# A change to a kernel

A Trainium2 kernel in Tile. Each change is traced through the code before it is run; then its result is given, and at the end why.

## The inputs

From the reference program:

~~~python
D_MODEL = 1024
BATCH = 1
SEQ = 256
DEPTH = 1
CONV_DIM = D_MODEL
CONV_WIDTH = 31
GMLP_DIM = D_MODEL
GMLP_HEADS = 8
GMLP_HEAD_DIM = GMLP_DIM // GMLP_HEADS
CHUNK = 128
N_EXPERTS = 32
TOP_K = 4
D_EXPERT = D_MODEL
SWIGLU_ALPHA = 1.702
SWIGLU_LIMIT = 7.0
MOE_BLOCK = 256
LN_EPS = 1e-5
DEEPNORM_ALPHA = (2.0 * DEPTH) ** 0.25
DEEPNORM_BETA = (8.0 * DEPTH) ** -0.25
N_MOD = 6
IN_WIDTHS = (CONV_DIM, CONV_DIM, GMLP_DIM, GMLP_DIM, D_MODEL, D_MODEL)
IN_DIM = sum(IN_WIDTHS)
IN_SPLITS = tuple(int(s) for s in np.cumsum(IN_WIDTHS)[:-1])
kernel_name = "conformer_gmlp_moe_deepnorm_block"
_first_inputs = setup_inputs
_narrow_inputs = setup_inputs
~~~

The reference program's inputs, by name, type and shape:

~~~text
x: float32 [1, 256, 1024]
c: float32 [1, 1024]
w_ada: float32 [1, 1024, 6144]
b_ada: float32 [1, 6144]
w_in: float32 [1, 1024, 6144]
b_in: float32 [1, 6144]
conv_w: float32 [1, 31, 1024]
conv_b: float32 [1, 1024]
ln_a_g: float32 [1, 1024]
ln_a_b: float32 [1, 1024]
w_pa: float32 [1, 1024, 1024]
b_pa: float32 [1, 1024]
ln_v_g: float32 [1, 1024]
ln_v_b: float32 [1, 1024]
w_s: float32 [1, 8, 128, 128]
b_s: float32 [1, 8, 128]
w_pb: float32 [1, 1024, 1024]
b_pb: float32 [1, 1024]
w_out: float32 [1, 1024, 1024]
b_out: float32 [1, 1024]
post1_g: float32 [1, 1024]
post1_b: float32 [1, 1024]
w_router: float32 [1, 1024, 32]
b_router: float32 [1, 32]
w_up: float32 [1, 32, 1024, 2048]
b_up: float32 [1, 32, 2048]
w_down: float32 [1, 32, 1024, 1024]
b_down: float32 [1, 32, 1024]
post2_g: float32 [1, 1024]
post2_b: float32 [1, 1024]
~~~

## The kernel

This version passes the check below. Parts that the changes do not touch are left out, as marked.

~~~python
from contextlib import ExitStack
import concourse.bass as bass
import concourse.tile as tile
from concourse import mybir
from concourse._compat import with_exitstack
F32 = mybir.dt.float32
F32R = mybir.dt.float32r
BF16 = mybir.dt.bfloat16
I32 = mybir.dt.int32
U32 = mybir.dt.uint32
AF = mybir.ActivationFunctionType
ALU = mybir.AluOpType
AX = mybir.AxisListType
ET = mybir.EngineType
PSUM = bass.MemoryType.PSUM
P = 128
D = 1024
T = 256
KC = D // P
NE = 32
TAPS = 31
EPS = 1e-5
ALPHA = 2.0 ** 0.25
LIMIT = 7.0
SWISH = 1.702
UNITS = 20
NRAW = 4
BIAS_AT = 12
NRING = 12
XRING = 4
HALVES = (0,)
WO_WORK = 5
MORE = (4, 4, 4, 1, 5, 4)
TAPS_AT = {14: 1, 15: 1, 36: 5, 29: 0, 23: 4, 45: 4}
WO_MODS = 1
PB_WORK = (2, 2, 2, 3, 4, 3)
STATS_AT = (4, 4, 5, 6, 7, 9)
POOL_TILES = (0, 2, 4, 6)
TAPS_PER_STEP = (3, 3, 3, 2, 3, 4, 5, 4)
DBG = None
@with_exitstack
def tile_decoder_block(ctx: ExitStack, tc: tile.TileContext,
                       x, c, w_ada, b_ada, w_in, b_in, conv_w, conv_b, ln_a_g, ln_a_b, w_pa, b_pa,
                       ln_v_g, ln_v_b, w_s, b_s, w_pb, b_pb, w_out, b_out, post1_g, post1_b,
                       w_router, b_router, w_up, b_up, w_down, b_down, post2_g, post2_b, out):
    nc = tc.nc
    V, S, G, PE = nc.vector, nc.scalar, nc.gpsimd, nc.tensor
    cst = ctx.enter_context(tc.tile_pool(name="cst", bufs=1))
    wp = ctx.enter_context(tc.tile_pool(name="wp", bufs=UNITS))
    psz = ctx.enter_context(tc.tile_pool(name="psz", bufs=4, space=PSUM))
    pst = ctx.enter_context(tc.tile_pool(name="pst", bufs=2, space=PSUM))
    psy = ctx.enter_context(tc.tile_pool(name="psy", bufs=2, space=PSUM))
    p1 = tc.tile_pool(name="p1", bufs=1)
    pp1 = p1.__enter__()
    ctx.enter_context(tc.manual_schedule(engines={ET.PE, ET.SP}))
    in_order = tc.manual_schedule(engines={ET.Activation, ET.DVE, ET.Pool})
    in_order.__enter__()
    def dbg(name, ap):
        if DBG is not None:
            DBG(nc, name, ap)
    def unit(name, dtype=F32):
        return wp.tile([P, 2048], dtype, tag="w", name=name)
    def unit_kt(name, dtype=F32):
        return unit(name, dtype).rearrange("p (k t) -> p k t", k=KC)
    def unit_jd(name, dtype=F32):
        return unit(name, dtype).rearrange("p (j d) -> p j d", j=2)
    def kt(t):
        return t.rearrange("p (k t) -> p k t", k=KC)
    def jd(t):
        return t.rearrange("p (j d) -> p j d", j=2)
    def hilo(name):
        return [unit_kt(name + "h", F32R), unit_kt(name + "l", F32R)]
    def ztile(name):
        return psz.tile([P, 512], F32, tag="z", name=name)
    def ttile(name):
        return pst.tile([P, 512], F32, tag="t", name=name)
    def ytile(name):
        return psy.tile([P, 512], F32, tag="y", name=name)
# ... lines 79 to 81 left out
    acc = unit_kt("acc")
    raws = [unit_kt(f"raw{i}") for i in range(NRAW)]
    hls = [hilo(f"hl{i}") for i in range(2)]
    hT = cT = hilo("hT")
    gT = mT = hilo("gT")
# ... lines 87 to 96 left out
    def raw_of(i):
        return start_raws[i] if i < 8 else raws[i % NRAW]
    released = set()
    def fetch():
        while taken[1] < len(plan):
            i = taken[1]
            last = i - NRAW if i >= 8 + NRAW else i % NRAW if i > 7 else None
            if last is not None and last not in released:
                return
            w, col0 = plan[i]
            nc.sync.dma_start(raw_of(i), w[0].rearrange("(k p) n -> p k n", p=P)[:, :, col0:col0 + T])
            taken[1] += 1
    def take(w, col0):
        i = taken[0]
        assert i < taken[1] and plan[i][1] == col0 and plan[i][0].tensor.name == w.tensor.name, (i, col0)
        taken[0] += 1
        return i
    def release(i):
        released.add(i)
        fetch()
    rows = pp1.tile([P, 4, P], F32, name="rows")
    V.memset(rows, 0.0)
    def row_load(dst0, src, i=0):
        n = src.shape[-1] // P
        nc.sync.dma_start(rows[dst0:dst0 + n, i, :], src.rearrange("o (r q) -> (o r) q", q=P))
    crow = pp1.tile([KC, P], F32, name="crow")
    nc.sync.dma_start(crow, c.rearrange("o (r q) -> (o r) q", q=P))
    nc.sync.dma_start(xt, x[0].rearrange("(j p) d -> p j d", p=P))
    row_load(0, b_ada, 3)
    row_load(0, b_in)
    row_load(48, conv_b)
# ... lines 128 to 130 left out
    row_load(80, b_pb)
    nc.sync.dma_start(rows[:124, 1:3, :],
                conv_w[0].rearrange("w (c q) -> (w c) q", q=P).rearrange("(h r) q -> r h q", h=2))
    fetch()
    def bcast_row(src, name):
        t = pp1.tile([P, D], F32, tag="bc", name=name, bufs=3)
        nc.sync.dma_start(t, src.to_broadcast([P, D]))
        return t
    zp = pp1.tile([P, KC * (T + TAPS - 1)], F32, name="zp")
# ... lines 140 to 143 left out
    gate1 = pp1.tile([P, D], F32, name="gate1")
    ident = cst.tile([P, P], F32, name="ident")
    G.memset(ident, 0.0)
    G.affine_select(out=ident, in_=ident, compare_op=ALU.not_equal, fill=1.0, base=0,
                    pattern=[[-1, P]], channel_multiplier=1)
    ones = cst.tile([P, 1], F32, name="ones")
    V.memset(ones, 1.0)
    esel = cst.tile([P, NE], F32, name="esel")
    V.tensor_reduce(esel, ident.rearrange("p (g e) -> p e g", e=NE), axis=AX.X, op=ALU.add)
    gsel = esel[:, 0:1]
    iota = cst.tile([P, P], F32, name="iota")
    G.iota(iota, pattern=[[1, P]], base=0, channel_multiplier=0, allow_small_or_imprecise_dtypes=True)
    iotap = cst.tile([P, 1], F32, name="iotap")
    G.iota(iotap, pattern=[[0, 1]], base=0, channel_multiplier=1, allow_small_or_imprecise_dtypes=True)
    fg, bg, pg, late = [], [], [], []
    def run_late():
        while late:
            late.pop(0)()
    def work(n, p=0):
        for i in range(n):
            for q in (fg, bg, fg, pg):
                if q:
                    q.pop(0)()
        for _ in range(min(MORE[p // 8] if p < 48 else 0, len(fg))):
            fg.pop(0)()
    def rsqrt_ops(y, v, t):
        yi = y.bitcast(I32)
        ops = [lambda: V.tensor_scalar(v, v, 0.5, 0.5 * EPS, op0=ALU.mult, op1=ALU.add),
               lambda: V.tensor_scalar(yi, v.bitcast(I32), -0.5, 0x5EF759DF - 2 ** 31, op0=ALU.mult, op1=ALU.add)]
        for _ in range(3):
            if v.shape[-1] == 1:
                ops += [lambda: V.scalar_tensor_tensor(t, y, v, y, op0=ALU.mult, op1=ALU.mult)]
            else:
                ops += [lambda: V.tensor_tensor(t, y, y, ALU.mult), lambda: V.tensor_tensor(t, t, v, ALU.mult)]
            ops += [lambda: V.scalar_tensor_tensor(y, t, 1.5, y, op0=ALU.subtract, op1=ALU.mult)]
        return ops
    def ln_ops(src, name):
        st = cst.tile([P, 2, 6], F32, tag="lnst", name=name + "st", bufs=2)
        mv = cst.tile([P, 4], F32, tag="lnmv", name=name + "mv", bufs=4)
        ops = [lambda q=q: V.bn_stats(st[:, q, :], src[:, q * 512:(q + 1) * 512]) for q in range(2)]
        ops += [lambda: V.bn_aggr(mv[:, 0:2], st)]
        return ops + rsqrt_ops(mv[:, 2:3], mv[:, 1:2], mv[:, 3:4]), mv[:, 0:1], mv[:, 2:3]
    def affine_parts(dst, src, g, b, name):
        ops, mu, rs = ln_ops(src, name)
        hs = [slice(q * 512, (q + 1) * 512) for q in range(2)]
        return ops[:3], ops[3:], [
            lambda q=q: V.scalar_tensor_tensor(dst[:, q], src[:, q], mu, g[:, q], op0=ALU.subtract, op1=ALU.mult)
            for q in hs], [
            lambda q=q: V.scalar_tensor_tensor(dst[:, q], dst[:, q], rs, b[:, q], op0=ALU.mult, op1=ALU.add) for q in hs]
    def weave(a, b):
        out = []
        for i in range(max(len(a), len(b))):
            out += a[i:i + 1] + b[i:i + 1]
        return out
    def affine_ops(dst, src, g, b, name):
        stats, chain, first, second = affine_parts(dst, src, g, b, name)
        return stats + weave(chain, [lambda: None] + first) + second
    def run(ops):
        for f in ops:
            if f:
                f()
    def flush():
        run(fg)
        fg.clear()
    def both(a, b):
        for f, g in zip(a, b):
            f()
            g()
    def transpose(dst, src):
        PE.transpose(dst, src, ident[:src.shape[0], :src.shape[0]])
    def split_into(dst, k, full):
        S.activation(dst[0][:, k, :], full, AF.Copy)
        late.append(lambda: V.tensor_tensor(dst[1][:, k, :], full, dst[0][:, k, :], ALU.subtract))
    pr = pp1.tile([P, 4, P], F32, name="pr")
    cond = cst.tile([P, KC], F32, name="cond")
    modc = cst.tile([P, 16], F32, name="modc")
    def mod_rows(h):
        unit_no = take(w_ada, h * T)
        w = raw_of(unit_no)
        ps = ytile(f"psmod{h}")
        for kk in range(2):
            for g in range(4):
                k = g * 2 + kk
                PE.matmul(ps[g * 32:(g + 1) * 32, :T], cond[:, k:k + 1].to_broadcast([P, 32]),
                          w[:, k, :], start=kk == 0, stop=kk == 1)
        release(unit_no)
        r = pp1.tile([P, T], F32, tag="modr", name=f"modr{h}", bufs=3)
        return r, lambda: S.activation(r, ps[:, :T], AF.Copy)
    def mod_col(h, r):
        tp = ttile(f"tpmod{h}")
        for q in range(2):
            PE.matmul(tp[:, q:q + 1], r[:, q * P:(q + 1) * P], gsel, start=True, stop=True)
        V.scalar_tensor_tensor(modc[:, h * 2:(h + 1) * 2], tp[:, 0:2], 1.0 if h >= 4 else 0.0,
                               pr[:, 3, h * 2:(h + 1) * 2], op0=ALU.add, op1=ALU.add)
    parts = []
    done = {}
    nsplit = [0, None]
    def need(w, col0, n=1):
        ids = []
        for i in range(n):
            ids.append(len(parts))
            parts.append((w, col0 + i * P))
        return ids
    def split_upto(n):
        while nsplit[0] <= min(n, len(parts) - 1):
            i = nsplit[0]
            nsplit[0] += 1
            w, col0 = parts[i]
            if i % 2 == 0:
                nsplit[1] = take(w, col0)
            cs = slice(i % 2 * P, (i % 2 + 1) * P)
            hl = hl_of(i)
            raw = raw_of(nsplit[1])
            S.activation(hl[0][:, :, cs], raw[:, :, cs], AF.Copy)
            def low(i=i, raw=raw, cs=cs, hl=hl, no=nsplit[1]):
                V.tensor_tensor(hl[1][:, :, cs], raw[:, :, cs], hl[0][:, :, cs], ALU.subtract)
                if i % 2:
                    release(no)
            late.append(low)
    special = {}
    def hl_of(i):
        return special.get(i // 2) or hls[i // 2 % 2]
    def mm3(ps, a, b, parts=(0, 1)):
        for part in parts:
            for k in range(part * KC // 2, (part + 1) * KC // 2):
                PE.matmul(ps, a[0][k], b[0][k], start=k == 0, stop=False)
                PE.matmul(ps, a[0][k], b[1][k], start=False, stop=False)
            for k in range(part * KC // 2, (part + 1) * KC // 2):
                PE.matmul(ps, a[1][k], b[0][k], start=False, stop=k == KC - 1)
    def ksl(a, lo, hi):
        return [a[:, k, lo:hi] for k in range(KC)]
    steps = []
    def dense_cm(w, col0, actT, emit, name, halves=False):
        tiles = {}
        def mm(ch, part, parts=(0, 1)):
            if 0 in parts:
                tiles[ch] = ztile(f"{name}p{ch}")
            ps = tiles[ch]
            c0 = part % 2 * P
            mm3(ps[:, :T], [ksl(a, c0, c0 + P) for a in hl_of(part)], [ksl(a, 0, T) for a in actT], parts)
            return (lambda: emit(ch, ps[:, :T])) if 1 in parts else None
        if halves:
            return [(ids[0] if q == 0 else None, lambda ch=ch, p=ids[0], q=q: mm(ch, p, (q,)))
                    for ch, ids in ((ch, need(w, col0 + ch * P)) for ch in range(8)) for q in range(2)]
        return [(ids[0], lambda ch=ch, p=ids[0]: mm(ch, p))
                for ch, ids in ((ch, need(w, col0 + ch * P)) for ch in range(8))]
    def dense_tm(w, col0, actT, emit, name):
        def mm(u, j, part):
            ps = ztile(f"{name}p{u}{j}")
            mm3(ps[:, :T], [ksl(a, j * P, (j + 1) * P) for a in actT], [ksl(a, 0, T) for a in hl_of(part)])
            return lambda: emit(j, u, ps[:, :T])
        out = []
        for u in range(4):
            ids = need(w, col0 + u * T, 2)
            out += [(ids[1], lambda u=u, j=j, p=ids[0]: mm(u, j, p)) for j in range(2)]
        return out
    def run_steps(steps):
        after = None
        for i, (p, f) in enumerate(steps):
            if p is not None:
                split_upto(p)
                run_late()
                split_upto(lookahead(steps, i))
            ev = f()
            if after:
                after()
            after = ev
            if p is not None:
                work(TAPS_AT.get(p, TAPS_PER_STEP[p // 8]) if p < 50 else PB_WORK[p - 50] if p < 56 else 1 if p < 64 else WO_WORK, p)
                run_late()
        if after:
            after()
        run_late()
    def conv_tap(w, k):
        i = w * KC + k
        return pr[:, 1 + i // 124, i % 124:i % 124 + 1]
    def tap(k, w):
        if w == 0:
            V.tensor_scalar(acc[:, k, :], zpv[:, k, 0:T], conv_tap(0, k), pr[:, 0, 48 + k:49 + k],
                            op0=ALU.mult, op1=ALU.add)
        else:
            V.scalar_tensor_tensor(acc[:, k, :], zpv[:, k, w:w + T], conv_tap(w, k), acc[:, k, :],
                                   op0=ALU.mult, op1=ALU.add)
    def pool_tap(k, w):
        if w == 0:
            S.activation(acc[:, k, :], zpv[:, k, 0:T], AF.Identity, scale=conv_tap(0, k), bias=pr[:, 0, 48 + k:49 + k])
        else:
            t = pp1.tile([P, T], F32, tag="ptap", name=f"pt{k}_{w}", bufs=3)
            S.activation(t, zpv[:, k, w:w + T], AF.Copy, scale=conv_tap(w, k))
            G.tensor_tensor(acc[:, k, :], acc[:, k, :], t, ALU.add)
    def emit_gate(ch, ps):
        S.activation(sg[:, ch, :], ps, AF.Sigmoid, bias=pr[:, 0, 8 + ch:9 + ch])
    def emit_val(ch, ps):
        V.scalar_tensor_tensor(zpv[:, ch, TAPS - 1:], ps, pr[:, 0, ch:ch + 1], sg[:, ch, :],
                               op0=ALU.add, op1=ALU.mult)
        for w in range(TAPS):
            if ch in POOL_TILES:
                pg.append(lambda k=ch, w=w: pool_tap(k, w))
            else:
                bg.append(lambda k=ch, w=w: tap(k, w))
    def emit_v(j, u, ps):
        V.tensor_tensor(vt[:, j, u * T:(u + 1) * T], ps, row_bc["bv"][:, u * T:(u + 1) * T], ALU.add)
        late.append(lambda: S.activation(vt[:, j, u * T:(u + 1) * T], vt[:, j, u * T:(u + 1) * T], AF.Gelu))
    def emit_u(ch, ps):
        S.activation(uT[:, ch, :], ps, AF.Gelu, bias=pr[:, 0, 16 + ch:17 + ch])
    def queue_lnv():
        ops = [affine_ops(vt[:, j, :], vt[:, j, :], row_bc["lvg"], row_bc["lvb"], f"lnv{j}") for j in range(2)]
        for p in zip(*ops):
            fg.extend(p)
    def prep_ws():
        G.affine_select(out=ws_raw, in_=ws_raw, compare_op=ALU.is_ge, fill=0.0, base=0,
                        pattern=[[0, 8], [-1, P]], channel_multiplier=1)
    def ws_T(hh):
        tp = ttile(f"tpws{hh}")
        for q in range(4):
            transpose(tp[:, q * P:(q + 1) * P], ws_raw[:, hh * 4 + q, :])
        return lambda: S.activation(wT[:, hh * 4:(hh + 1) * 4, :], tp.rearrange("p (h t) -> p h t", h=4), AF.Copy)
    def mix(h):
        tp = ttile(f"tpmix{h}")
        for j in range(2):
            PE.matmul(tp[:, j * P:(j + 1) * P], vt[:, j, h * P:(h + 1) * P], wT[:, h, :], start=True, stop=True)
        def ev():
            gf = pp1.tile([P, T], F32, tag="chk", name=f"gf{h}", bufs=2)
            V.tensor_tensor(gf.rearrange("p (j t) -> p j t", j=2), tp[:, :T].rearrange("p (j t) -> p j t", j=2),
                            bs[:, h:h + 1, :].to_broadcast([P, 2, P]), ALU.add)
            V.tensor_tensor(gf, gf, uT[:, h, :], ALU.mult)
            split_into(gT, h, gf)
        return ev
    mods = [(dst[:, q * T:(q + 1) * T], 8 + i * 4 + q)
            for i, dst in enumerate((gate1, shift2, scale2, gate2)) for q in range(4)]
    pend = []
    def mod_a():
        dst, h = mods.pop(0)
        r, ev = mod_rows(h)
        pend.append((dst, h, r))
        p = h % 4 * 32
        def with_bias():
            ev()
            G.tensor_tensor(r[p:p + 1, :], r[p:p + 1, :], bada[p:p + 1, h // 4 - 2, :], ALU.add)
        return with_bias
    def mod_b():
        dst, h, r = pend.pop(0)
        ps = ytile(f"psbc{h}")
        PE.matmul(ps[:, :T], gsel.to_broadcast([P, P]), r, start=True, stop=True)
        return lambda: S.activation(dst, ps[:, :T], AF.Copy)
    def emit_sig(dst, col):
        return lambda ch, ps: S.activation(dst[:, ch, :], ps, AF.Sigmoid, bias=pr[:, 0, col + ch:col + ch + 1])
    def emit_pb(ch, ps):
        V.scalar_tensor_tensor(sgB[:, ch, :], ps, pr[:, 0, 80 + ch:81 + ch], sgB[:, ch, :], op0=ALU.add, op1=ALU.mult)
    def emit_pa(ch, ps):
        V.scalar_tensor_tensor(sgA[:, ch, :], ps, pr[:, 0, 72 + ch:73 + ch], sgA[:, ch, :], op0=ALU.add, op1=ALU.mult)
        V.tensor_tensor(sgA[:, ch, :], sgA[:, ch, :], sgB[:, ch, :], ALU.add)
        split_into(mT, ch, sgA[:, ch, :])
    row_bc = {}
    wr = U_e[:, D:D + KC * NE].rearrange("p (k e) -> p k e", k=KC)
    br = cst.tile([P, NE], F32, name="br")
    gf0 = cst.tile([P, 1], F32, name="gf0")
    e0i = cst.tile([1, 1], I32, name="e0i")
    kbase = cst.tile([P, 2], F32, name="kbase")
    tabf = cst.tile([1, 40], F32, name="tabf")
    onesb = cst.tile([P, 1], BF16, name="onesb")
    bada = pp1.tile([P, 4, T], F32, name="bada")
    def loads_v():
        nc.sync.dma_start(bada[0:P:32, :, :], b_ada[:, 2 * D:].rearrange("o (i g t) -> (o g) i t", i=4, g=4))
        nc.sync.dma_start(br, b_router.to_broadcast([P, NE]))
        row_bc.update(bv=bcast_row(b_in[:, 3 * D:4 * D], "bv"), lvg=bcast_row(ln_v_g, "lvg"),
                      lvb=bcast_row(ln_v_b, "lvb"))
        nc.sync.dma_start(bs.rearrange("p h t -> p (h t)"), b_s.rearrange("o h t -> o (h t)").to_broadcast([P, D]))
    def loads_out():
        row_bc.update(bout=bcast_row(b_out, "bout"), p1g=bcast_row(post1_g, "p1g"), p1b=bcast_row(post1_b, "p1b"))
    def first_expert():
        V.memset(onesb, 1.0)
        V.memset(tabf[:, 36:40], 0.0)
        g8 = cst.tile([P, 8], F32, name="g8")
        gi = cst.tile([P, 8], U32, name="gi")
        V.max(g8, br)
        V.max_index(gi, g8, br)
        V.tensor_copy(gf0, gi[:, 0:1])
        V.tensor_copy(e0i, gi[0:1, 0:1])
        V.tensor_scalar(kbase[:, 0:1], gf0, iotap, 65536.0, op0=ALU.is_equal, op1=ALU.mult)
        V.tensor_tensor(kbase[:, 0:1], kbase[:, 0:1], iotap, ALU.subtract)
    ag = dense_cm(w_in, D, hT, emit_gate, "ag")
    av = dense_cm(w_in, 0, hT, emit_val, "av")
    vv = dense_tm(w_in, 3 * D, hT, emit_v, "v")
    uu = dense_cm(w_in, 2 * D, hT, emit_u, "u")
    gb = dense_cm(w_in, 5 * D, hT, emit_sig(sgB, 40), "gb")
    ga = dense_cm(w_in, 4 * D, hT, emit_sig(sgA, 32), "ga")
    pb = dense_cm(w_pb, 0, gT, emit_pb, "pb", True)
    pa = dense_cm(w_pa, 0, cT, emit_pa, "pa")
    def pads():
        G.memset(zpv[:, :, 0:TAPS - 1], 0.0)
    seq = ag[:1] + [(None, loads_v)] + ag[1:2] + [(None, lambda: ws_T(0))] + ag[2:4] + [(None, lambda: ws_T(1))] + ag[4:]
    seq += [(None, first_expert)]
    seq += [(None, pads)] + av + vv + [(None, queue_lnv)] + uu
    seq += [(None, flush), (None, loads_out)]
    def mod_at(ch):
        return [[(None, mod_a)], [(None, mod_b)]][ch % 2]
    for ch in range(8):
        seq += [(None, lambda h=ch: mix(h)), gb[ch]] + mod_at(ch)
    for ch in range(8):
        seq += [ga[ch]] + mod_at(ch)
    cm = cst.tile([P, 2, 3], F32, name="cm")
    def chan_sum(src, name):
        ps = ytile(name)
        for kk in range(2):
            for g in range(4):
                PE.matmul(ps[g * 32:(g + 1) * 32, :T], ones.to_broadcast([P, 32]), src[:, g * 2 + kk, :], start=kk == 0, stop=kk == 1)
        csum = pp1.tile([P, T], F32, tag="modr", name=name + "s", bufs=3)
        return csum, lambda: S.activation(csum, ps[:, :T], AF.Copy, scale=-1.0 / D if src is acc else 1.0 / D)
    def to_rows(col, name):
        ps = ytile(name)
        for j in range(2):
            PE.matmul(ps[:, j * P:(j + 1) * P], col[:, j:j + 1].to_broadcast([P, P]), ident, start=True, stop=True)
        return ps[:, :T]
    def conv_done():
        while bg or pg:
            work(1)
    sums = {}
    def conv_mean1():
        sums["mean"], ev = chan_sum(acc, "psmu")
        return ev
    def conv_mean2():
        ps = ytile("psmub")
        PE.matmul(ps[:, :T], gsel.to_broadcast([P, P]), sums["mean"], start=True, stop=True)
        def ev():
            for k in range(KC):
                V.tensor_tensor(acc[:, k, :], acc[:, k, :], ps[:, :T], ALU.add)
                S.activation(sq[:, k, :], acc[:, k, :], AF.Square)
        return ev
    def conv_var0():
        sums["var"], ev = chan_sum(sq, "psvar")
        return ev
    def conv_var1():
        ps = ytile("psvarc")
        for j in range(2):
            PE.matmul(ps[:, j:j + 1], sums["var"][:, j * P:(j + 1) * P], gsel, start=True, stop=True)
        def ev():
            V.tensor_copy(cm[:, :, 0], ps[:, 0:2])
            run(rsqrt_ops(cm[:, :, 1], cm[:, :, 0], cm[:, :, 2]))
        return ev
    def conv_var2():
        ps = to_rows(cm[:, :, 1], "psvarb")
        def ev():
            S.activation(rsw, ps, AF.Copy)
            for k in range(KC):
                fg.append(lambda k=k: conv_a(k))
                if k:
                    fg.append(lambda k=k - 1: conv_b_(k))
            fg.append(lambda: conv_b_(KC - 1))
        return ev
    def conv_a(k):
        V.scalar_tensor_tensor(acc[:, k, :], acc[:, k, :], pr[:, 0, 56 + k:57 + k], rsw, op0=ALU.mult, op1=ALU.mult)
        S.activation(sq[:, k, :], acc[:, k, :], AF.Sigmoid, bias=pr[:, 0, 64 + k:65 + k])
    def conv_b_(k):
        V.scalar_tensor_tensor(acc[:, k, :], acc[:, k, :], pr[:, 0, 64 + k:65 + k], sq[:, k, :],
                               op0=ALU.add, op1=ALU.mult)
        split_into(cT, k, acc[:, k, :])
    def pre_pa():
        nc.sync.dma_start(wr, w_router[0].rearrange("(p k) e -> p k e", p=P))
        flush()
        bout = row_bc["bout"]
        for j in range(2):
            fg.append(lambda j=j: V.scalar_tensor_tensor(xt[:, j, :], xt[:, j, :], ALPHA, bout,
                                                         op0=ALU.mult, op1=ALU.add))
        fg.append(lambda: V.tensor_scalar(scale2, scale2, 1.0, None, op0=ALU.add))
    def gated_bias():
        fg.append(lambda: V.tensor_tensor(row_bc["bout"], row_bc["bout"], gate1, ALU.mult))
    seq += [(None, gated_bias)]
    stats = [conv_done, conv_mean1, conv_mean2, conv_var0, conv_var1, conv_var2]
    for ch in range(8):
        for q in range(2):
            seq += [pb[ch * 2 + q]] + [(None, f) for f, at in zip(stats, STATS_AT) if at == ch * 2 + q]
        seq += mod_at(ch)
    seq += [(None, pre_pa)]
    seq += pa + [(None, mod_a)] * WO_MODS
    wo = need(w_out, 0, 8)
    special.update({wo[2] // 2: hilo("wo3"), wo[4] // 2: hls[1], wo[6] // 2: hT})
    wops = {}
    held, held2 = [], []
    def ln2_apart(nmu, rs):
        for n in range(2):
            o = h2[:, 0, n * 512:(n + 1) * 512]
            S.activation(o, xt[:, 0, n * 512:(n + 1) * 512], AF.Identity, bias=nmu)
            S.activation(o, o, AF.Copy, scale=rs)
            G.tensor_tensor(o, o, scale2[:, n * 512:(n + 1) * 512], ALU.mult)
            G.tensor_tensor(o, o, shift2[:, n * 512:(n + 1) * 512], ALU.add)
    def wo_step(j, n, u):
        if u == 0:
            wops[n] = ztile(f"wop{j}{n}")
        ps = wops[n]
        mm3(ps[:, u * T:(u + 1) * T], [ksl(a, j * P, (j + 1) * P) for a in mT],
            [ksl(a, 0, T) for a in hl_of(wo[n * 4 + u * 2])])
        def ev():
            cols = slice(n * 512, (n + 1) * 512)
            if n == 0:
                wops["ln"] = affine_parts(xt[:, j, :], xt[:, j, :], row_bc["p1g"], row_bc["p1b"], f"lnp{j}")
            stats, chain, first, second = wops["ln"]
            res = [lambda: V.tensor_tensor(yo[n], ps, gate1[:, cols], ALU.mult),
                   lambda: V.tensor_tensor(xt[:, j, cols], yo[n], xt[:, j, cols], ALU.add), stats[n]]
            if n == 0:
                run(weave(held, res))
                held.clear()
                return
            run(weave(res, held2[:2]) + stats[2:] + weave(chain, held2[2:] + first) + second)
            if j == 0:
                ops, mu, rs = ln_ops(xt[:, 0, :], "ln20")
                run(ops[:3])
                held.extend(ops[3:] + [lambda: V.tensor_scalar(mu, mu, -1.0, None, op0=ALU.mult), lambda: ln2_apart(mu, rs)])
                held2.clear()
                return
            stats, chain, first, second = affine_parts(h2[:, j, :], xt[:, j, :], scale2, shift2, f"ln2{j}")
            run(stats)
            held.extend(chain)
            held2[:] = first + second
        return ev if u else None
    seq += [(wo[n * 4 + u * 2 + 1] if j == 0 else wo[7], lambda j=j, n=n, u=u: wo_step(j, n, u))
            for j in range(2) for n in range(2) for u in range(2)]
    seq += [(None, f) for f in [mod_a] * (3 - WO_MODS) + [mod_b, mod_a, mod_b]]
    seq_ln = [(None, f) for f in [mod_b]*2]
    def lookahead(seq, i):
        lim = [q for q, _ in seq[i:] if q is not None][:3]
        return max(seq[i][0], min(lim[-1], seq[i][0] + (2 if seq[i][0] < 63 else 4)))
    upto, nmod = -1, 8
    for i, (p, f) in enumerate(seq + seq_ln):
        if f is mod_a:
            plan.append((w_ada, nmod * T))
            nmod += 1
        elif p is not None:
            while upto < min(lookahead(seq, i), len(parts) - 1):
                upto += 1
                if upto % 2 == 0:
                    plan.append(parts[upto])
    tpc = ttile("tp_c")
    transpose(tpc[:, :KC], crow)
    S.activation(cond, tpc[:, :KC], AF.Sigmoid)
    V.tensor_tensor(cond, cond, tpc[:, :KC], ALU.mult)
    lnx = [ln_ops(xt[:, j, :], f"ln0{j}") for j in range(2)]
    both(lnx[0][0], lnx[1][0])
    for j in range(2):
        V.tensor_scalar(xn[:, j, :], xt[:, j, :], lnx[j][1], lnx[j][2], op0=ALU.subtract, op1=ALU.mult)
    rs_ = {}
    xps = []
    for h in range(9):
        if h > 1:
            if h == 8:
                split_upto(0)
            mod_col(h - 1, rs_[h - 1])
        for k in (2 * (h - 5), 2 * (h - 5) + 1) if h > 4 else ():
            hf = pp1.tile([P, T], F32, tag="chk", name=f"hf{k}", bufs=2)
            V.tensor_scalar(hf, xps[k // 2][:, k % 2 * T:(k % 2 + 1) * T], modc[:, 8 + k:9 + k], modc[:, k:k + 1],
                            op0=ALU.mult, op1=ALU.add)
            split_into(hT, k, hf)
        if h < 8:
            rs_[h], ev = mod_rows(h)
            ev()
        run_late()
        if h == 1:
            tp = ttile("tp_rows")
            for i in range(4):
                transpose(tp[:, i * P:(i + 1) * P], rows[:, i, :])
            V.tensor_copy(pr.rearrange("p a b -> p (a b)"), tp)
            for kp in range(KC // 2):
                xps.append(ztile(f"xps{kp}"))
                for kk in range(2):
                    for j in range(2):
                        k = kp * 2 + kk
                        transpose(xps[kp][:, kk * T + j * P:kk * T + (j + 1) * P], xn[:, j, k * P:(k + 1) * P])
            mod_col(0, rs_[0])
    nc.sync.dma_start(ws_raw, w_s[0].rearrange("h t s -> t h s"))
    prep_ws()
    def reg(i, hi, engs):
        return nc.values_load(tabi[0:1, i:i + 1], min_val=0, max_val=hi, engines=engs)
    def lmax(r, M=256):
        return r * (M // 2 + 1) <= T * 4
    ubs = cst.tile([P, P], F32, name="ubs")
    up_b, count, nub = {}, [0], [0]
    def load_expert(r):
        e = reg(r, NE - 1, [ET.SP]) if r else nc.values_load(e0i, min_val=0, max_val=NE - 1, engines=[ET.SP])
        kw = {} if r == 0 else dict(cond=nact_l > r - 1)
        tiles = []
        def unit(name):
            count[0] += 1
            if r and (count[0] - 1) % (NRING + XRING) >= NRING:
                return wk.tile([P, 2048], F32, tag="w", name=name, bufs=XRING)
            return wp.tile([P, 2048], F32, tag="w", name=name)
        ub = ubs[nub[0] % 2 * 32:][:16, :]
        nub[0] += 1
        nc.sync.dma_start(ub, b_up[0][bass.ds(e, 1)].rearrange("o (c q) -> (o c) q", q=P), **kw)
        up_b[r] = (nub[0] - 1) % 2 * 32, cst.tile([P, 16], F32, tag="ubT", name=f"ubT{r}", bufs=2) if lmax(r) else None
        for h in range(2):
            for q in range(4):
                t = unit(f"u{r}{h}{q}").rearrange("p (k a n) -> p k a n", k=2, a=2)
                nc.sync.dma_start(t.rearrange("p k a n -> p (k a) n"), w_up[0][bass.ds(e, 1)].rearrange(
                    "o (p k) (a n) -> p (o k a) n", p=P, a=2)[:, q * 4:(q + 1) * 4, h * 512:(h + 1) * 512], **kw)
                tiles.append(t)
        for q in range(4):
            t = unit(f"d{r}{q}").rearrange("p (k n) -> p k n", k=2)
            nc.sync.dma_start(t, w_down[0][bass.ds(e, 1), q * T:(q + 1) * T, :].rearrange(
                "o (k p) n -> p (o k) n", p=P), **kw)
            tiles.append(t)
        return tiles
    run_steps(seq)
    flush()
    run_late()
# ... lines 648 to 650 left out
    def h2_T(j, banks):
        for i, tp in enumerate(banks):
            for k in range(4):
                transpose(tp[:, k * P:(k + 1) * P], h2[:, j, i * 4 + k:D:KC])
        return [t.rearrange("p (k t) -> p k t", k=4) for t in banks]
# ... lines 656 to 661 left out
    stage = [[t.rearrange("p k t -> p (k t)")[:, i * D:(i + 1) * D] for t in hls[0]] for i in range(2)]
    def part(i, src, eng):
        hi, lo = [t[:, i % 2 * 512:(i % 2 + 1) * 512] for t in stage[i // 2 % 2]]
        S.activation(hi, src, AF.Copy)
        eng.tensor_tensor(lo, src, hi, ALU.subtract)
        return hi, lo
    def up_srcs(U):
        return [U[k // 2][:, k % 2, a, :] for k in range(KC) for a in range(2)]
    for q in range(2):
        G.tensor_tensor(xl[:, ks2[q], j0], h2T[:, ks2[q], j0], xh[:, ks2[q], j0], ALU.subtract)
    srcs0 = up_srcs(first[0:4])
    early = [part(i, srcs0[i], G) for i in range(4)]
    run_steps(seq_ln)
    p1.__exit__(None, None, None)
    wk = ctx.enter_context(tc.tile_pool(name="wk", bufs=1))
# ... lines 677 to 681 left out
    gsl = wk.tile([P, 1536], F32, name="gsl")
# ... lines 683 to 689 left out
    def parts_ahead(srcs, done=()):
        done = list(done) or [part(i, srcs[i], V) for i in range(3)]
        for i in range(len(srcs)):
            if len(done) <= i + 3 < len(srcs):
                done.append(part(i + 3, srcs[i + 3], V))
            yield done[i]
    def up_parts(U):
        return parts_ahead(up_srcs(U))
    def down_parts(Dt):
        return parts_ahead([Dt[k // 2][:, k % 2, n * 512:(n + 1) * 512] for k in range(KC) for n in range(2)])
# ... lines 700 to 705 left out
    for q in range(2):
        V.tensor_tensor(xl[:, ks2[q], j1], v[q], xh[:, ks2[q], j1], ALU.subtract)
    dbg("x1", xt)
    dbg("h2", h2)
# ... lines 710 to 716 left out
    ew = cst.tile([P, 2, 4], F32, name="ew")
    es = cst.tile([P, 2, 2], F32, name="es")
    wd = cst.tile([P, 2, NE], F32, name="wd")
    oh = aTs[:, 512:512 + 4 * NE].rearrange("p (q e) -> p q e", q=4)
    cnt = cst.tile([NE, 4], F32, name="cnt")
    mkT = lgT[:NE, :]
    cmp = aTs[:NE, 832:832 + NE]
    wR = cst.tile([P, 2, NE], F32, name="wR")
    trow = aTs[:1, 640:768].rearrange("p (q e) -> p q e", q=4)
    tabi = cst.tile([1, 40], I32, name="tabi")
    mR = cst.tile([P, 2, NE], BF16, name="mR")
    pos = cst.tile([P, 2, NE], F32, name="pos")
    gate2w = wk.tile([P, D], F32, name="gate2w")
    S.activation(gate2w, gate2, AF.Copy)
    def top_experts():
# ... lines 732 to 737 left out
        for j in range(2):
            PE.matmul(tb[1][:, j * NE:(j + 1) * NE], lgT[:, j * P:(j + 1) * P], esel, start=True, stop=True)
        V.tensor_tensor(logits, tb[1][:, :2 * NE].rearrange("p (j e) -> p j e", j=2),
                        br[:, None, :].to_broadcast([P, 2, NE]), ALU.add)
        for j in range(2):
            V.max(m8[:, j, :], logits[:, j, :])
            V.max_index(i8[:, j, :], m8[:, j, :], logits[:, j, :])
            V.tensor_scalar(ew[:, j, :], m8[:, j, 0:4], m8[:, j, 0:1], None, op0=ALU.subtract)
            if j == 0:
                yield
# ... lines 748 to 751 left out
        V.reciprocal(es[:, :, 1], es[:, :, 0])
        V.tensor_tensor(ew, ew, es[:, :, 1:2].to_broadcast([P, 2, 4]), ALU.mult)
        for j in range(2):
            yield
# ... lines 756 to 760 left out
    def counts():
        for j in range(2):
            transpose(yb[0][:NE, j * P:(j + 1) * P], wd[:, j, :])
    def counts_v():
        V.tensor_copy(wdT, yb[0][:NE, :T])
        V.tensor_scalar(mkT, wdT, 0.0, None, op0=ALU.is_gt)
        V.tensor_reduce(cnt[:, 0:1], mkT, axis=AX.X, op=ALU.add)
        V.scalar_tensor_tensor(cnt[:, 1:2], cnt[:, 0:1], 64.0, kbase[:NE, 0:1], op0=ALU.mult, op1=ALU.add)
        V.tensor_scalar(tri, iota, iotap, None, op0=ALU.is_gt)
    def ranks():
        PE.matmul(yb[1][:NE, :NE], cnt[:, 1:2].to_broadcast([NE, NE]), ident[:NE, :NE], start=True, stop=True)
    def ranks_v():
        V.tensor_scalar(cmp, yb[1][:NE, :NE], cnt[:, 1:2], None, op0=ALU.is_gt)
        V.tensor_reduce(cnt[:, 2:3], cmp, axis=AX.X, op=ALU.add)
        V.tensor_scalar(perm[:NE, :], iota[:NE, :NE], cnt[:, 2:3], None, op0=ALU.is_equal)
    def tables():
        PE.matmul(tb[0][0:1, :NE], cnt[:, 0:1], perm[:NE, :], start=True, stop=True)
        PE.matmul(tb[0][0:1, NE:2 * NE], iotap[:NE, :], perm[:NE, :], start=True, stop=True)
        for j in range(2):
            PE.matmul(tb[1][:, j * NE:(j + 1) * NE], wdT[:, j * P:(j + 1) * P], perm[:NE, :], start=True, stop=True)
    def tables_v():
        V.tensor_copy(trow[:, 0:2, :], tb[0][0:1, :2 * NE].rearrange("p (a e) -> p a e", a=2))
        V.tensor_copy(tabf[:, 0:NE], trow[:, 1, :])
        for q, lim in enumerate((0.0, 32.0, 64.0, 128.0)):
            V.tensor_scalar(trow[:, 2, 1:], trow[:, 0, 1:], lim, None, op0=ALU.is_gt)
            V.tensor_reduce(tabf[:, 32 + q:33 + q], trow[:, 2, 1:], axis=AX.X, op=ALU.add)
        V.tensor_copy(tabi, tabf)
    def weights_v():
        V.tensor_copy(wR, tb[1][:, :2 * NE].rearrange("p (j e) -> p j e", j=2))
        V.tensor_scalar(mR, wR, 0.0, None, op0=ALU.is_gt)
    def positions():
        pp = yb[1]
        PE.matmul(pp[:, 0:NE], tri, mR[:, 0, :], start=True, stop=True)
        PE.matmul(pp[:, NE:2 * NE], tri, mR[:, 1, :], start=True, stop=False)
        PE.matmul(pp[:, NE:2 * NE], onesb.to_broadcast([P, P]), mR[:, 0, :], start=False, stop=True)
    def positions_v():
        V.tensor_scalar(pos, wR, 0.0, 1000.0, op0=ALU.is_le, op1=ALU.mult)
        V.tensor_tensor(pos, pos, yb[1][:, :2 * NE].rearrange("p (j e) -> p j e", j=2), ALU.add)
    def up_bias(r):
        b = up_b[r][0]
        PE.transpose(yb[0][:, :16], ubs[b:b + 16, :], ident[b:b + 16, b:b + 16])
    def up_bias_v(r):
        V.tensor_copy(up_b[r][1][:, :8], yb[0][:, :8])
        V.tensor_scalar(up_b[r][1][:, 8:], yb[0][:, 8:16], 1.0, None, op0=ALU.add)
    def down_biases(bdn):
# ... lines 806 to 809 left out
        for n in range(2):
            for j in range(2):
                PE.matmul((tb, yb)[n][j], wdT[:, j * P:(j + 1) * P], bdn[:, n * 512:(n + 1) * 512], start=True, stop=True)
        for n in range(2):
            cols = slice(n * 512, (n + 1) * 512)
# ... lines 815 to 820 left out
    def preload():
        t = cst.tile([P, 1], F32, tag="pre", name="pre", bufs=2)
        S.activation(t, gsel, AF.Sigmoid)
    def spread(ops, n):
        return [ops[i:i + n] for i in range(0, len(ops), n)]
    def large_up(banks, ahead, between):
        for i, w in enumerate(ahead):
            if i == KC:
                yield
            k, a = i // 2, i % 2
            for c in range(4):
                o = banks[c][:, a * T:(a + 1) * T]
                ws = [t[:, c * P:(c + 1) * P] for t in w]
                PE.matmul(o, ws[0], xh[:, k, :], start=i == 0, stop=False)
                PE.matmul(o, ws[0], xl[:, k, :], start=False, stop=False)
                PE.matmul(o, ws[1], xh[:, k, :], start=False, stop=i == 2 * KC - 1)
            run(between[i] if i < len(between) else [])
    def large_act(r, h, banks):
        bT = up_b[r][1]
        ops = []
        for i in range(0, 4, 2):
            g, s, l = tmp
            g2, l2 = [t.rearrange("p (c t) -> p c t", c=2) for t in (g, l)]
            cs = slice(h * 4 + i, h * 4 + i + 2)
            def lin(c, src, g2=g2, l2=l2):
                cc, z = h * 4 + c, src
                return [lambda: V.tensor_scalar(g2[:, c % 2], z[:, :T], bT[:, cc:cc + 1], LIMIT,
                                                op0=ALU.add, op1=ALU.min),
                        lambda: V.tensor_scalar(l2[:, c % 2], z[:, T:], bT[:, 8 + cc:9 + cc], LIMIT + 1.0,
                                                op0=ALU.add, op1=ALU.min)]
            ops += lin(i, banks[i]) + lin(i + 1, banks[i + 1]) + [
                lambda g=g, s=s: S.activation(s, g, AF.Sigmoid, scale=SWISH),
                lambda g=g, s=s: V.tensor_tensor(g, g, s, ALU.mult),
                lambda g=g, l=l: V.scalar_tensor_tensor(g, l, 1.0 - LIMIT, g, op0=ALU.max, op1=ALU.mult),
                lambda g2=g2, cs=cs: S.activation(aTh[:, cs, :], g2, AF.Copy),
                lambda g2=g2, cs=cs: V.tensor_tensor(aTl[:, cs, :], g2, aTh[:, cs, :], ALU.subtract)]
        return ops
    def large_down(r, Dt, between):
        for i, w in enumerate(down_parts(Dt)):
# ... lines 860 to 862 left out
            for j in range(2):
                js = slice(j * P, (j + 1) * P)
                o = zb[j * 2 + n]
                PE.matmul(o, aTh[:, k, js], w[0], start=k == 0, stop=False)
                PE.matmul(o, aTh[:, k, js], w[1], start=False, stop=False)
                PE.matmul(o, aTl[:, k, js], w[0], start=False, stop=k == KC - 1)
            run(between[i] if i < len(between) else [])
        for j in range(2):
            for n in range(2):
# ... lines 872 to 875 left out
                if r:
                    V.tensor_tensor(yacc[:, j, cols], yacc[:, j, cols], t, ALU.add)
                else:
                    V.scalar_tensor_tensor(yacc[:, j, cols], xt[:, j, cols], ALPHA, t, op0=ALU.mult, op1=ALU.add)
    def one_hots(r):
        Gt = wk.tile([P, 2, P], F32, tag="G", name=f"G{r}")
        for j in range(2):
            V.tensor_scalar(Gt[:, j, :], iota, pos[:, j, r:r + 1], None, op0=ALU.is_equal)
        return Gt
    def hilo_of(dst, ks, src):
        S.activation(dst[0][:, ks, :], src, AF.Copy)
        V.tensor_tensor(dst[1][:, ks, :], src, dst[0][:, ks, :], ALU.subtract)
    def gather(M, Gt, gT1):
        ng = P // M
        if M == P:
            tps = [t.rearrange("p (k m) -> p k m", k=4) for t in tb]
            for kp in range(2):
# ... lines 893 to 895 left out
                hilo_of((xmh, xml), slice(kp * 4, kp * 4 + 4), tps[kp])
        else:
            nk = KC // ng
            xg = tmp[0][:, :nk * P]
# ... lines 900 to 906 left out
        for j in range(2):
            for g in range(ng):
                PE.matmul(tp[g * M:(g + 1) * M, j * P:(j + 1) * P], Gt[:, j, :M], ident, start=True, stop=True)
        if M < P:
            for k in range(nk):
# ... lines 912 to 915 left out
    def swiglu(g, s, l, zs):
        V.tensor_scalar(g, zs[0], LIMIT, None, op0=ALU.min)
        S.activation(s, g, AF.Sigmoid, scale=SWISH)
        V.tensor_scalar(l, zs[1], LIMIT, -LIMIT, op0=ALU.min, op1=ALU.max)
        V.tensor_tensor(g, g, s, ALU.mult)
        V.scalar_tensor_tensor(l, l, 1.0, g, op0=ALU.add, op1=ALU.mult)
    def bias_row(o, r, a, c, M, start):
        b = up_b[r][0]
        i = b + a * 8 + c
        PE.matmul(o, ident[b:b + 16, i:i + 1].to_broadcast([16, M]), ubs[b:b + 16, :], start=start, stop=False)
    def small_up(r, U, h, M, mid=None):
        ng = P // M
        C = 512 // ng
# ... lines 929 to 934 left out
        for k in range(KC):
            for g in range(ng):
                PE.matmul(z[g * M:(g + 1) * M, :, :C], xT[:, k, :M], U[k // 2][:, k % 2, :, g * C:(g + 1) * C],
                          start=False, stop=k == KC - 1)
            if mid and k == 3:
                mid()
# ... lines 941 to 943 left out
    def medium_up(r, U, h, pieces):
# ... lines 945 to 950 left out
        for k in range(KC):
            for a in range(2):
                PE.matmul(zs[a], xmh[:, k, :], w[0], start=False, stop=False)
                PE.matmul(zs[a], xmh[:, k, :], w[1], start=False, stop=False)
                PE.matmul(zs[a], xml[:, k, :], w[0], start=False, stop=k == KC - 1)
                w = next(ahead, None)
            if k in pieces:
# ... lines 958 to 960 left out
    def medium_T(h):
        for b in range(4):
            transpose(tb[h][:, b * P:(b + 1) * P], tmp[2][:, b * P:(b + 1) * P])
        hilo_of((amh, aml), slice(h * 4, h * 4 + 4), tb[h].rearrange("p (k m) -> p k m", k=4))
    def medium_down(r, Dt, gT1):
        ahead = down_parts(Dt)
        for k in range(KC):
# ... lines 968 to 970 left out
            for n in range(2):
                w = next(ahead)
                PE.matmul(yb[n], amh[:, k, :], w[0], start=k == 0, stop=False)
                PE.matmul(yb[n], amh[:, k, :], w[1], start=False, stop=False)
                PE.matmul(yb[n], aml[:, k, :], w[0], start=False, stop=k == KC - 1)
            if k == 0:
                swiglu(*tmp, zb[2:4])
        scatter(r, gT1)
    def act_T(h, M):
        nb = 4 * M // P
        tp = tb[h]
        for b in range(nb):
            transpose(tp[:, b * P:(b + 1) * P], act[:, h, b * P:(b + 1) * P])
        V.tensor_copy(aT[h][:, :, :M].rearrange("p (g b) m -> p b g m", b=nb),
                      tp[:, :nb * P].rearrange("p (b g m) -> p b g m", b=nb, g=P // M))
    def small_down(r, Dt, M, gT1):
        ng, nb = P // M, 4 * M // P
        py = yb
# ... lines 989 to 1000 left out
    def scatter(r, gT1):
        for n in range(2):
            cols = slice(n * 512, (n + 1) * 512)
            y = tmp[2 - n]
            V.tensor_tensor(y, yb[n], gate2w[:, cols], ALU.mult)
            for j in range(2):
                ps = zb[n * 2 + j]
                PE.matmul(ps, gT1[:, j, :], y, start=True, stop=True)
                V.scalar_tensor_tensor(yacc[:, j, cols], ps, wR[:, j, r:r + 1], yacc[:, j, cols],
                                       op0=ALU.mult, op1=ALU.add)
    def arms(r, f):
        def nest(lst):
            if not lst:
                return
            (cond, M), rest = lst[0], lst[1:]
            with tc.If(cond) as cm:
                f(M)
            if rest:
                with cm.Else():
                    nest(rest)
# ... lines 1021 to 1025 left out
    def expert(r, W, hot, nxt):
        gT1 = wk.tile([P, 2, P], F32, tag="gT1", name=f"gT1{r}")
        def up0(M):
            preload()
            if M == 256:
# ... lines 1031 to 1033 left out
                return
            ev = gather(M, hot, gT1)
            if M == P:
                yield from medium_up(r, W[0:4], 0, {0: ev})
                return
            yield from small_up(r, W[0:4], 0, M)
            ev()
        def up1(M):
            preload()
            if M == 256:
                yield from large_up(tb + yb, up_parts(W[4:8]), spread(large_act(r, 0, zb), 2))
            elif M == P:
                yield from medium_up(r, W[4:8], 1, {0: lambda: swiglu(*tmp, zb[0:2]), 4: lambda: medium_T(0)})
            else:
                yield from small_up(r, W[4:8], 1, M, lambda: act_T(0, M))
        def down(M):
            if M >= P:
                preload()
            if M == P:
                yield from medium_down(r, W[8:12], gT1)
            elif M == 256:
                yield from large_down(r, W[8:12], spread(large_act(r, 1, tb + yb), 3))
            else:
                yield from small_down(r, W[8:12], M, gT1)
        def stage_of(f, halves):
            gens = {}
            def begin(M):
                gens[M] = f(M)
                next(gens[M])
                if not halves:
                    finish(M)
            def finish(M):
                for _ in gens[M]:
                    pass
# ... lines 1068 to 1071 left out
        stage_of(up1, lmax(r) and 1 in HALVES)
        hot = one_hots(nxt) if nxt is not None else None
        stage_of(down, lmax(r) and 2 in HALVES)
        return hot
# ... lines 1076 to 1093 left out
    def slot(s):
        if s + 1 in stops or s + 1 == NE:
            nxt = None
        else:
            nxt = order[s + 1]
            if s == BIAS_AT:
                bdn = wp.tile([P, 2048], F32, tag="w", name="bdn")[:NE, :D]
                nc.sync.dma_start(bdn, b_down[0])
            loaded[s + 1] = load_expert(nxt)
        state["hot"] = expert(order[s], loaded.pop(s), state["hot"], nxt)
        if s == BIAS_AT:
            down_biases(bdn)
    def tail(s):
        with tc.If(nact > order[s] - 1):
            loaded[s] = load_expert(order[s])
            state["hot"] = one_hots(order[s])
            while True:
                slot(s)
                s += 1
                if s in stops or s == NE:
                    break
            if s < NE:
                tail(s)
# ... lines 1117 to 1139 left out
_INS = ["x", "c", "w_ada", "b_ada", "w_in", "b_in", "conv_w", "conv_b", "ln_a_g", "ln_a_b", "w_pa", "b_pa",
        "ln_v_g", "ln_v_b", "w_s", "b_s", "w_pb", "b_pb", "w_out", "b_out", "post1_g", "post1_b",
        "w_router", "b_router", "w_up", "b_up", "w_down", "b_down", "post2_g", "post2_b"]
_OUTS = [((1, T, D), "float32")]
def kernel(**inputs):
# ... lines 1145 to 1151 left out
    for name in _INS:
        a = _np.ascontiguousarray(inputs[name])
        arrays[f"in_{name}_dram"] = a
        args.append(nc.dram_tensor(f"in_{name}_dram", a.shape, _mybir.dt.from_np(a.dtype), kind="ExternalInput").ap())
    for i, (shape, dtype) in enumerate(_OUTS):
        dt = _mybir.dt.from_np(_np.dtype(dtype))
        args.append(nc.dram_tensor(f"out_{i}_dram", shape, dt, kind="ExternalOutput").ap())
# ... lines 1159 to 1164 left out
~~~

## The check

Each version is built for the chip and then run in the instruction-level simulator with its race detector on. The run must end, and the outputs must be finite and agree with the reference within bounds. A version can fail by a data race, a semaphore race, a deadlock, NaN or inf, wrong values, a read of memory that it has not written, or a refusal by the build. The simulator fills memory that was never written with NaN and refuses most reads of bytes that still belong to an earlier tile. Tile gives a tile its slot at its first write; tiles of one tag take their slots in the order in which the code first writes them, while other ready work may be reordered; a deadlock over slots is found when the kernel is built. The race detector takes semaphore waits and drains, with what follows from them, as order. Queue order serves between TensorE's matmuls and transposes, except in the row-tile case below; on another engine it does not order a compute instruction's write after an earlier compute instruction's read, whatever the distance. It also counts as data races, when nothing orders them, two engines on one PSUM bank and 32-partition quadrant, reads included; two matmuls from different row tiles of one tiling mode into one bank and quadrant; and two Pool instructions in which different Q7 cores both read or both write the same 16 partitions, the cores being counted from each operand's start partition. A wait on an engine's compute instruction covers its earlier compute instructions. Most reads of SBUF or PSUM bytes last written under another tensor's name are refused, padding included.

## Change 1, to the kernel above

~~~diff
--- before.py
+++ after.py
@@ -33,6 +33,7 @@
 MORE = (4, 4, 4, 1, 5, 4)
 TAPS_AT = {14: 1, 15: 1, 36: 5, 29: 0, 23: 4, 45: 4}
 WO_MODS = 1
+LAG = 2
 PB_WORK = (2, 2, 2, 3, 4, 3)
 STATS_AT = (4, 4, 5, 6, 7, 9)
 POOL_TILES = (0, 2, 4, 6)
@@ -436,8 +437,15 @@
     seq += [(None, first_expert)]
     seq += [(None, pads)] + av + vv + [(None, queue_lnv)] + uu
     seq += [(None, flush), (None, loads_out)]
+    nab = [0, 0]
     def mod_at(ch):
-        return [[(None, mod_a)], [(None, mod_b)]][ch % 2]
+        if ch % 2 == 0:
+            nab[0] += 1
+            return [(None, mod_a)]
+        if nab[0] - nab[1] > LAG:
+            nab[1] += 1
+            return [(None, mod_b)]
+        return []
     for ch in range(8):
         seq += [(None, lambda h=ch: mix(h)), gb[ch]] + mod_at(ch)
     for ch in range(8):
@@ -514,7 +522,7 @@
         for q in range(2):
             seq += [pb[ch * 2 + q]] + [(None, f) for f, at in zip(stats, STATS_AT) if at == ch * 2 + q]
         seq += mod_at(ch)
-    seq += [(None, pre_pa)]
+    seq += [(None, mod_b)] * (nab[0] - nab[1]) + [(None, pre_pa)]
     seq += pa + [(None, mod_a)] * WO_MODS
     wo = need(w_out, 0, 8)
     special.update({wo[2] // 2: hilo("wo3"), wo[4] // 2: hls[1], wo[6] // 2: hT})
@@ -558,8 +566,8 @@
         return ev if u else None
     seq += [(wo[n * 4 + u * 2 + 1] if j == 0 else wo[7], lambda j=j, n=n, u=u: wo_step(j, n, u))
             for j in range(2) for n in range(2) for u in range(2)]
-    seq += [(None, f) for f in [mod_a] * (3 - WO_MODS) + [mod_b, mod_a, mod_b]]
-    seq_ln = [(None, f) for f in [mod_b]*2]
+    seq += [(None, f) for f in [mod_a, mod_a, mod_b, mod_a, mod_b]]
+    seq_ln = [(None, f) for f in [mod_b] * 2]
     def lookahead(seq, i):
         lim = [q for q, _ in seq[i:] if q is not None][:3]
         return max(seq[i][0], min(lim[-1], seq[i][0] + (2 if seq[i][0] < 63 else 4)))
~~~

### Trace

1. The hunks in order.
- Constant `LAG = 2` is added; it touches no memory.
- `mod_at` gains the counter `nab`. An even `ch` still gives `mod_a`. An odd `ch` gives `mod_b` only if `nab[0] - nab[1] > LAG`, otherwise nothing. This moves the reads of the `modr` tiles (SBUF, `bufs=3`), the `psy` tiles `psbc{h}`, and the writes of `gate1`, `shift2`, `scale2`.
- Before `pre_pa`, `nab[0] - nab[1]` more `mod_b` steps are queued.
- After the `wo` steps the list is written `[mod_a, mod_a, mod_b, mod_a, mod_b]`; `seq_ln` gains only spaces.

2. Last hunk first, since it closes at once. `[mod_a] * (3 - WO_MODS)` with `WO_MODS = 1` is two `mod_a`, then `mod_b, mod_a, mod_b`. The new list is the same five functions.

3. Do the calls still balance? `mods` has 4 × 4 = 16 entries, h = 8 to 23. The `mod_at` loops (mix/gb, ga, pb) give 4 + 4 + 4 = 12 `mod_a`, `WO_MODS` gives 1, the late list 3: 16. `mod_b`: the loops plus the drain give 12 by construction, the late list 2, `seq_ln` 2: 16. `pend` is a FIFO, so each `mod_b` takes the oldest row. Neither list runs dry.

4. Trip by trip, calling the n-th `mod_a` a_n, its tile r_n and its reader b_n (h = n + 7).
- Mix loop: ch0 a1; ch1 1−0 = 1, nothing; ch2 a2; ch3 2−0 = 2, nothing; ch4 a3; ch5 3 > 2, b1; ch6 a4; ch7 4−1 = 3, b2.
- ga loop: a5, b3, a6, b4, a7, b5, a8, b6.
- pb loop: ch0 a9; ch1 9−6 = 3, b7; ch2 a10; ch3 b8; ch4 a11; ch5 b9; ch6 a12; ch7 b10.
- Drain: 12 − 10 = 2, so b11 and b12.
In these loops three rows are live after each `mod_a` from a3 on; after each `mod_b`, two.

5. Do three live rows fit? `r = pp1.tile([P, T], F32, tag="modr", name=f"modr{h}", bufs=3)` gives three slots. In the mix loop r1, r2, r3 occupy all three; b1 reads r1 before a4's tile is written. Rows alone fit exactly, with none to spare.

6. Who else uses the tag? `chan_sum`: `csum = pp1.tile([P, T], F32, tag="modr", name=name + "s", bufs=3)`. It is called by `conv_mean1` (tile `psmus`) and `conv_var0` (tile `psvars`). Both sit in the pb loop, placed by `STATS_AT = (4, 4, 5, 6, 7, 9)` against `ch * 2 + q`: done and mean1 at 4, mean2 at 5, var0 at 6, var1 at 7, var2 at 9.

7. The pb loop in sequence, with the live `modr` tiles.
- After ch1's b7: r8, r9.
- ch2: pb[4], `conv_done`, `conv_mean1`. Its `ev` writes `psmus`: r8, r9, psmus, three of three.
- pb[5], `conv_mean2`: the matmul reading `sums["mean"]` is the last use of `psmus`, so that slot can be released: r8, r9.
- ch2's `mod_at`: a10, whose `with_bias` writes r10: r8, r9, r10, three of three. It takes the slot freed by `psmus`; with allocation from a free pool this is satisfiable.
- ch3: pb[6], then `conv_var0`, whose `ev` writes `psvars`. A fourth tile is now wanted, with r8, r9 and r10 all unread.

8. Could one of r8, r9, r10 have been released by then? The readers of a row are the ACT copy, the Pool add `G.tensor_tensor(r[p:p + 1, :], ...)` and the matmul in `mod_b`: `PE.matmul(ps[:, :T], gsel.to_broadcast([P, P]), r, start=True, stop=True)`. A release depends on every accessor. The first `mod_b` for any of the three is b8, at ch3's `mod_at`, which the loop adds only after both q trips: after pb[7] and after `conv_var1`.

9. Could the delayed evacuation change the order? `run_steps` calls `ev = f()`, then the previous `after()`. Step a10 returns `with_bias`; step pb[6] issues matmuls and then runs `with_bias`, the first write of r10. Step `conv_var0` issues its channel-sum matmuls and runs pb[6]'s evacuation. Step pb[7] issues its matmuls and then runs `S.activation(csum, ps[:, :T], AF.Copy, ...)`, the first write of `psvars`. Step `conv_var1` issues `PE.matmul(ps[:, j:j + 1], sums["var"][:, j * P:(j + 1) * P], gsel, ...)`. Only then does step b8 issue its matmul on r8. Thus r10 is first written before `psvars`, and tiles of one tag keep that order.

10. Could PE issue b8 ahead of `conv_var1`? `ctx.enter_context(tc.manual_schedule(engines={ET.PE, ET.SP}))` holds PE to program order, and `in_order` does so for Activation, DVE and Pool during this phase. The Trainium skill's TensorE page lets only weight loads be pulled ahead; matmuls stay in program order. So the cycle is: the ACT write of `psvars` waits for a `modr` slot; the earliest such release follows b8's matmul; b8's matmul stands behind `conv_var1`'s matmul on PE; that matmul reads `psvars` and waits for the ACT write. Nothing outside the loop breaks it.

11. Did the former sequence avoid this? There every odd `ch` gave `mod_b`, so after ch1 no row was live; at ch3 only r10 was live when `psvars` was written, two of three slots. The new lag adds two rows, making four. The count agrees with the former version being buildable.

12. Remaining places. `gated_bias` reads `gate1` after the ga loop; `gate1` needs b1 to b4 and b6 has been issued, so it holds written data. `scale2` is rows 9 to 12; b12 precedes `pre_pa`, which only queues the `+ 1.0` after its `flush()`, and b12's copy runs as `after()` right behind that `f()`, so the queued add comes later. `plan` appends `w_ada` entries where `mod_a` stands in `seq`; those positions relative to the weight steps are unchanged, so `take` still matches. The `psy` tiles are each evacuated one step after their matmul; moving `mod_b` does not hold any of them longer.

13. Weighing. The only fault found is the slot shortage in `modr` at `conv_var0`, and it does not depend on timing: four tiles are needed, three slots exist, and the release sits behind the blocked matmul on an in-order queue. Values, races and unwritten reads show nothing that would come first. No left-out line is involved, as `chan_sum`, `mod_rows`, `run_steps` and the sequence are printed. The forecast is a deadlock over slots, found when the kernel is built.

Verdict before the run: it deadlocks (chance of passing: 3 in 100).

### Result

The version deadlocked.

~~~text
DeadlockException: Deadlock detected!
Tile psvars_2659 (needed by I-2672, InstActivation from kernel.py::460) is waiting for a slot of tag 'modr' of pool 'p1' (bufs=3); all of that tag's slots are held by modr15_2398, modr16_2508, modr17_2614.
If the tiles on a line above must be live at the same time, raise bufs= for their tag or give some of them another tag.
  line 1167, in kernel: with _tile.TileContext(nc) as tc:
~~~

## Trying a fix

Step 7, with steps 8 to 10, found this fault: `psvars_2659` is the `psvars` tile of `conv_var0`, I-2672 is its ACT write, and `modr15_2398`, `modr16_2508`, `modr17_2614` are r8, r9 and r10. A repair must house the channel sums outside `modr`.

~~~diff
--- before.py
+++ after.py
@@ -457,5 +457,5 @@
             for g in range(4):
                 PE.matmul(ps[g * 32:(g + 1) * 32, :T], ones.to_broadcast([P, 32]), src[:, g * 2 + kk, :], start=kk == 0, stop=kk == 1)
-        csum = pp1.tile([P, T], F32, tag="modr", name=name + "s", bufs=3)
+        csum = pp1.tile([P, T], F32, tag="chk", name=name + "s", bufs=2)
         return csum, lambda: S.activation(csum, ps[:, :T], AF.Copy, scale=-1.0 / D if src is acc else 1.0 / D)
     def to_rows(col, name):
~~~

The `chk` slots have the same shape, and their last printed users, `gf6` and `gf7`, are read out before the pb loop, so both sums find a slot without extra SBUF. The rows alone then need three `modr` slots, also in the late list, where b13 precedes a16. The risk left is a fault hidden by the deadlock: `shift2` and `scale2` are written later, and their allocation is not printed. That risk weighs little. Chance of passing: 88 in 100.

The patched version passed the check.

The run confirms that no slot cycle is left and that `LAG = 2` builds and passes; the patched version was not run on a chip. The patch cures the fault: the sums take `chk` slots whose earlier tiles are already read, and the delayed `mod_b` steps all stay. "A repair must house the channel sums outside `modr`" is too strong: `LAG = 1` would also leave a slot free for each sum.

## Why change 1 failed

The rule is the message's and Tile's: once all slots of a tag are held, a new tile waits until one of them is released, and the build deadlocks if every such release stands, on an engine kept in order, behind an instruction that needs the waiting tile. `tc.manual_schedule(engines={ET.PE, ET.SP})` fixes that order here. Before the change each odd `ch` read the row made in the even `ch` before it, so at most one row was live beside a channel sum.

On a chip. The build stops while the instructions are being ordered, so no program exists and nothing reaches a chip.

The trace in hindsight. Steps 7 to 10 decided it: the count of four tiles for three slots at `conv_var0`, and the release behind `conv_var1`, both hold.

Step 8 is false in one detail: "The readers of a row are the ACT copy". `S.activation(r, ps[:, :T], AF.Copy)` writes the row; its readers are the Pool add and the `mod_b` matmul. The conclusion stands, because a release waits for every accessor.

Step 9 is also false in one detail, "runs pb[6]'s evacuation": `pb[6]` is the first half of its channel, for which `mm` returns `None`, so nothing is evacuated there. The order of `r10` before `psvars` is unchanged.

The deadlock shows that Tile did not reorder the PE work to escape. Step 12's clearances of values and `psy` use could not be tested by the failing build; the patched version, which keeps the lag and the drain before `pre_pa`, passed and agrees with them.

To carry over. When a change delays the consumers of a rotating tile, count the live tiles at every allocation under the same tag, those of other users included, here `psvars` in `chan_sum`. Then check whether the consumer that frees a slot is queued, on an in-order engine, behind an instruction that needs the blocked tile.
